# A change to a kernel

A Trainium2 kernel in raw Bass. Each change is traced through the code before it is run; then its result is given, and at the end why.

## The inputs

From the reference program:

~~~python
D_MODEL = 1024
BATCH = 1
SEQ = 512
DEPTH = 1
DEC_BATCH = 8
DEC_SEQ = 1
PAST_LEN = 2048
PAGE_SIZE = 128
N_META = 16
GLA_HEADS = 4
GLA_DK = 64
GLA_DV = 128
GLA_LOWRANK = 16
GLA_GATE_TAU = 16.0
GLA_CHUNK = 64
SWA_HEADS = 8
SWA_KV_HEADS = 2
SWA_HEAD_DIM = 64
SWA_GROUP = SWA_HEADS // SWA_KV_HEADS
WINDOW = 128
SWA_BLOCK = 128
NUM_BUCKETS = 32
MAX_DISTANCE = 128
N_EXPERTS = 32
TOP_K = 4
D_FF = 1024
SWIGLU_ALPHA = 1.702
SWIGLU_LIMIT = 7.0
MOE_BLOCK = 128
RMS_EPS = 1e-6
GLA_QK = GLA_HEADS * GLA_DK
GLA_V = GLA_HEADS * GLA_DV
SWA_Q = SWA_HEADS * SWA_HEAD_DIM
SWA_KV = SWA_KV_HEADS * SWA_HEAD_DIM
MIX_WIDTH = GLA_V + SWA_Q
IN_SIZES = (GLA_QK, GLA_QK, GLA_V, GLA_V, GLA_LOWRANK, SWA_Q, SWA_KV, SWA_KV)
D_IN = GLA_QK * 2 + GLA_V * 2 + GLA_LOWRANK + SWA_Q + SWA_KV * 2
kernel_name = "hymba_gla_swa_sink_moe_step"
_drawn_inputs = setup_inputs
def setup_inputs(seed: int = 0) -> dict:
    key = jax.random.key(seed)
    ks = iter(jax.random.split(key, 32))
    f32 = jnp.float32
    def nrm(shape, scale=1.0):
        return jax.random.normal(next(ks), shape, f32) * scale
    def gain(shape):
        return 1.0 + nrm(shape, 0.1)
    return {
        "x_prompt": nrm((BATCH, SEQ, D_MODEL)),
        "x_sample": nrm((DEC_BATCH, DEC_SEQ, D_MODEL)),
        "state_gla": nrm((DEPTH, DEC_BATCH, GLA_HEADS, GLA_DK, GLA_DV)),
        "cache_swa_k": nrm((DEPTH, DEC_BATCH, WINDOW, SWA_KV_HEADS, SWA_HEAD_DIM)),
        "cache_swa_v": nrm((DEPTH, DEC_BATCH, WINDOW, SWA_KV_HEADS, SWA_HEAD_DIM)),
        "meta_tokens": nrm((N_META, D_MODEL)),
        "rel_bias_table": nrm((NUM_BUCKETS, SWA_HEADS), 0.5),
        "g_mix": gain((DEPTH, D_MODEL)),
        "w_in": nrm((DEPTH, D_MODEL, D_IN), D_MODEL ** -0.5),
        "w_a_up": nrm((DEPTH, GLA_LOWRANK, GLA_QK), GLA_LOWRANK ** -0.5),
        "b_a": nrm((DEPTH, GLA_QK), 0.1),
        "g_gla_out": gain((DEPTH, GLA_DV)),
        "g_swa_out": gain((DEPTH, SWA_Q)),
        "attn_sinks": nrm((DEPTH, SWA_HEADS), 0.5),
        "w_out": nrm((DEPTH, MIX_WIDTH, D_MODEL), MIX_WIDTH ** -0.5),
        "g_ffn": gain((DEPTH, D_MODEL)),
        "w_router": nrm((DEPTH, D_MODEL, N_EXPERTS), D_MODEL ** -0.5),
        "b_router": nrm((DEPTH, N_EXPERTS), 0.01),
        "w_up": nrm((DEPTH, N_EXPERTS, D_MODEL, 2 * D_FF), D_MODEL ** -0.5),
        "b_up": nrm((DEPTH, N_EXPERTS, 2 * D_FF), 0.01),
        "w_down": nrm((DEPTH, N_EXPERTS, D_FF, D_MODEL), D_FF ** -0.5),
        "b_down": nrm((DEPTH, N_EXPERTS, D_MODEL), 0.01),
        "g_final": gain((D_MODEL,)),
    }
def setup_inputs(seed=0):
    import zlib
    import numpy as np
    out = dict(_drawn_inputs(seed))
    spreads = {}
    factors = {'attn_sinks': 8.0, 'b_up': 8.0, 'b_down': 8.0}
    for name, (base, spread) in spreads.items():
        noise = np.random.default_rng([zlib.crc32(name.encode()), seed]).standard_normal(out[name].shape)
        drawn = base * np.exp(spread * noise) if base else spread * noise
        out[name] = jnp.asarray(drawn.astype(out[name].dtype))
    for name, factor in factors.items():
        out[name] = (out[name] * factor).astype(out[name].dtype)
    return out
~~~

## The kernel

This version passes the check below. Parts that the changes do not touch are left out, as marked.

~~~python
import math
from contextlib import ExitStack
import concourse.bass as bass
from concourse import mybir
F32 = mybir.dt.float32
F32R = mybir.dt.float32r
BF16 = mybir.dt.bfloat16
I32 = mybir.dt.int32
U32 = mybir.dt.uint32
ALU = mybir.AluOpType
ACT = mybir.ActivationFunctionType
AX = mybir.AxisListType.X
P = 128
D = 1024
KT = D // P
SEQ, META, NS = 512, 16, 8
SMALL = META + NS
PT = SEQ // P
NTILE = PT + 1
T = SMALL + SEQ
HALF = T // 2
TOK = SEQ + NS
GH, DK, DV, LOWRANK, CHUNK = 4, 64, 128, 16, 64
QH, KVH, HD, WIN = 8, 2, 64, 128
NE, TOPK, FF = 32, 4, 1024
ALPHA, LIMIT, EPS, TAU = 1.702, 7.0, 1e-6, 16.0
# ... lines 27 to 36 left out
MAXBLK = NE + TOK * TOPK // SUB + 1
EARLY_TILES = PT
BLKS = MAXBLK + 3
# ... lines 40 to 42 left out
UNIT = 2048
COLS = D // 2 // 32
UPU, DNU = 8, 4
# ... lines 46 to 50 left out
NVEC = 2 * KT + 2
SLOT = [9, 11, 10, 5, 6, 0, 1, 2, 3, 4, 7, 8]
def moe_layer(nc, x_prompt, x_sample, state_gla, cache_k, cache_v, meta, bias_tab, g_mix, w_in, w_a_up, b_a,
# ... lines 54 to 62 left out
    with ExitStack() as ctx:
# ... lines 64 to 82 left out
        ident = keep("ident", [P, P])
# ... lines 84 to 102 left out
        R = Region(RAW0, SPL0)
        raw = R("raw", [P, UPB, UNIT])
        R = Region(SPL0, SPL0 + KT * T * 4)
# ... lines 106 to 114 left out
        R = Region(SPL0 + KT * T * 4, GV0)
# ... lines 116 to 132 left out
        R.at = max(R.at, ahead_at + AHEAD * UNIT * 4)
# ... lines 134 to 146 left out
        R = Region(RAW0, SPL0)
# ... lines 148 to 154 left out
        R = Region(SPL0, KEEP0)
# ... lines 156 to 166 left out
        B = Region(gla0 + 3 * 2 * T * 4, R.at)
# ... lines 168 to 175 left out
        B = Region(R.at, R.at + NTILE * KVH * HD * 4)
        own_pos_k = B("own_pos_k", [P, NTILE, TOPK, NE])
        lst = Region(R.at, B.at)("lst", [P, 3, BLKS])
        sv = R("sv", [P, NTILE, KVH * HD])
        B = Region(R.at, R.at + NS * 2 * DV * 4)
# ... lines 181 to 189 left out
        g_mixT, g_outT, b_aT = vecT[:, 0:KT], vecT[:, KT:2 * KT], vecT[:, 2 * KT:NVEC]
        b_col = R("b_col", [P, 1])
        sum_ident = R("sum_ident", [P, NE])
        vec_rows = R("vec_rows", [NVEC, P])
        stat = R("stat", [P, 16])
        sink_bc = R("sink_bc", [P, QH])
        sink_col = R("sink_col", [QH, 1])
        row_ok = R("row_ok", [SMALL, 1])
# ... lines 198 to 204 stand in the diff
        hot_sb = R("hot_sb", [BUCKETS, WIN])
        bias_s = R("bias_s", [QH, WIN])
        at_block.append(Region(chunk_at, R.at)("at_block3", [P, NTILE, BLKS]))
        norm = R("norm", [P, 48])
        soft = R("soft", [P, 4, QH])
# ... lines 210 to 214 left out
        B = Region(SPL0, SPL0 + KT * T * 4)
        a_gla = B("a_gla", [P, GH, P])
        B.at += UPU * SUB * 4
        blk_diag = B("blk_diag", [BLKS, 3, BLKS])
        lg_parts = B("lg_parts", [P, P])
        tables_at = B.at
        B = Region(gla0, gla0 + 3 * 2 * T * 4)
# ... lines 222 to 226 left out
        B = Region(RAW0, w_ab_end)
        w_out_sb = B("w_out_sb", [P, KT, D])
        xr = B("xr", [P, D])
        B = Region(w_c0, x_at)
        probs = B("probs", [P, QH, 2 * P])
        pT = B("pT", [P, 4, 4, P])
# ... lines 233 to 238 stand in the diff
        o_s = nc.alloc_sbuf_tensor_at("o_s", [QH, NS, P], F32, offset=base + x_at)
        sig_small = nc.alloc_sbuf_tensor_at("sig_small", [SMALL, GH * DV], F32, offset=base + x_at)
        B = Region(x_at + D * 4, SPL0)
# ... lines 242 to 251 left out
        mix_small = nc.alloc_sbuf_tensor_at("mix_small", [P, D], F32, offset=base + RAW0 + 11 * UNIT * 4)
        q_swa = B("q_swa", [P, NS, QH])
        var_small = B("var_small", [SMALL, D // 2])
        B = Region(tables_at, SPL0 + KT * T * 4)
# ... lines 256 to 274 left out
        ps = ctx.enter_context(nc.psum_tensor("ps", [P, 8, 512], F32))
        ld_x = [sem(f"ld_x{t}") for t in range(NTILE)]
        ld_win = [sem(f"ld_win_{c}") for c in "abcd"]
        ld_tables, ld_gmix, ld_small, ld_biases = sem("ld_tables"), sem("ld_gmix"), sem("ld_small"), sem("ld_biases")
        cols_made = sem("cols_made")
        ld_wout, ld_sample, ld_new_rows, ld_attn = sem("ld_wout"), sem("ld_sample"), sem("ld_new_rows"), sem("ld_attn")
# ... lines 281 to 294 left out
        ksT_psum, ksT_copied, s_score_psum, s_shifted, s_exp, s_probs = (
            sem("ksT_psum"), sem("ksT_copied"), sem("s_score_psum"), sem("s_shifted"), sem("s_exp"), sem("s_probs"))
        s_pT_psum, s_pT_copied, s_pv_psum, s_o_copied = sem("s_pT_psum"), sem("s_pT_copied"), sem("s_pv_psum"), sem("s_o_copied")
        score_psum, max_ready, exp_done, pT_psum, pT_copied, pv_psum, pv_copied = (
            sem("score_psum"), sem("max_ready"), sem("exp_done"), sem("pT_psum"), sem("pT_copied"), sem("pv_psum"), sem("pv_copied"))
        m_var, m_root, mix_ready, mixT_psum, mixT_ready, out_psum, small_made = (
            sem("m_var"), sem("m_root"), sem("mix_ready"), sem("mixT_psum"), sem("mixT_ready"), sem("out_psum"), sem("small_made"))
        x2_var, x2_root, h2_ready, h2_stored = sem("x2_var"), sem("x2_root"), sem("h2_ready"), sem("h2_stored")
        h2T_psum, h2T_ready, part_psum, part_copied, lg_psum, top_ready, gate_exp, routed = (
# ... lines 304 to 328 left out
        def bc(ap, axis, shape):
            return ap.unsqueeze(axis).to_broadcast(list(shape))
# ... lines 331 to 342 left out
        class Own:
            def __init__(self, eng, s, start=0):
                self.eng, self.s, self.start, self.n = eng, s, start, 0
            def step(self, ins):
                ins.then_inc(self.s, 1)
                self.n += 1
                return ins
            def settle(self):
                self.eng.wait_ge(self.s, self.start + self.n)
            def do(self, ins):
                self.step(ins)
                self.settle()
# ... lines 355 to 369 left out
        def expert(e, b):
            if isinstance(b, int) and b == 0:
                return 0
            at = slice(b, b + 1) if isinstance(b, int) else bass.ds(b, 1)
            return e.value_load(blk_row[0:1, at], min_val=0, max_val=NE - 1)
        def is_new(e, b):
            at = slice(BLKS + b, BLKS + b + 1) if isinstance(b, int) else bass.ds(b + BLKS, 1)
# ... lines 377 to 380 left out
        POS_BANK, ORDER_BANK, TABLE_AT = 4, 6, 2 * NE
# ... lines 382 to 389 left out
        def _(pool):
# ... lines 391 to 437 left out
            pool.memset(scan_keep[:, META:SMALL], 0.0).then_inc(scan_set, 1)
            pool.memset(scan_keep[:, SMALL:T:CHUNK], 0.0).then_inc(scan_set, 1)
            pool.wait_ge(rowp_psum, NROWP)
            made.do(pool.memset(zeros[:], 0.0))
            made.do(pool.memset(chosen[:, 0], 0.0))
            made.do(pool.memset(pT[:, 0], 0.0))
            made.do(pool.memset(pT[:, 2], 0.0))
            pool.drain().then_inc(mixer_left, 1)
            pool.wait_ge(mix_ready, 2 * PT + 1)
            pool.wait_ge(o_psum, NTILE)
            own.do(pool.memset(x_rows[:], 0.0))
            pool.sem_inc(y_free, 1)
            pool.wait_ge(h2_stored, 16 * EARLY_TILES)
            pool.wait_ge(slots_cleared, CLEARED)
# ... lines 452 to 500 left out
        def _(sp):
            def load_up(e, j, cond):
                src = w_up[0, column(e)].rearrange("a (p c) n -> c p (a n)", c=UPU)[j]
                if cond is None:
                    sp.dma_start(raw[:, SLOT[j], :], src).then_inc(landed[j], 16)
                else:
                    sp.sem_inc(weights_asked, 1)
                    sp.dma_start(raw[:, SLOT[j], :], src, cond=cond).then_inc(landed[j], 16)
            def load_ahead(e, j, cond):
                src = w_up[0, column(e)].rearrange("a (p c) n -> c p (a n)", c=UPU)[j]
                sp.dma_start(ahead[:, j, :], src, cond=cond).then_inc(ahead_landed, 16)
            def load_down(e, j, cond):
                src = w_down[0, column(e)].rearrange("a (p c r) n -> c p (a r n)", c=DNU, r=2)[j]
                if cond is None:
                    sp.dma_start(raw[:, SLOT[UPU + j], :], src).then_inc(landed[UPU + j], 16)
                else:
                    sp.sem_inc(weights_asked, 1)
                    sp.dma_start(raw[:, SLOT[UPU + j], :], src, cond=cond).then_inc(landed[UPU + j], 16)
            for j in range(UPB):
                sp.sem_inc(landed[j], 16)
            sp.dma_start(x_sb[0:META, 0, :], meta).then_inc(ld_x[0], 16)
            sp.dma_start(x_sb[META:SMALL, 0, :], x_sample.rearrange("b s d -> (b s) d")).then_inc(ld_x[0], 16)
            for i in range(PT):
                sp.dma_start(x_sb[:, 1 + i, :], x_prompt[0, P * i:P * i + P, :]).then_inc(ld_x[1 + i], 16)
            for c, (dst, c0, c1) in enumerate(((w_a_cols, GA, SV), (w_b_cols, 0, GV), (w_c_cols, GV, GA), (w_d_cols, SV, DIN))):
                sp.dma_start(dst[:], w_in[0, :, c0:c1].rearrange("(k p) n -> p k n", p=P)).then_inc(ld_win[c], 16)
# ... lines 527 to 533 left out
            for src, dst in ((cache_k, k_s), (cache_v, v_s)):
                for j0, j1 in ((0, WIN - 16), (WIN - 16, WIN - 1)):
                    sp.dma_start(dst[j0:j1, :, :], src[0, :, j0 + 1:j1 + 1].rearrange("b j g d -> j b (g d)")).then_inc(ld_sample, 16)
            sp.wait_ge(colp_psum, NCOLP)
            sp.dma_start(xr[0:META, :], meta).then_inc(ld_xr, 16)
            sp.dma_start(xr[META:SMALL, :], x_sample.rearrange("b s d -> (b s) d")).then_inc(ld_xr, 16)
            sp.wait_ge(sv_copied, 1)
            sp.dma_start(v_s[WIN - 1:WIN, :, :], sv[META:SMALL, 0, :]).then_inc(ld_new_rows, 16)
            sp.wait_ge(rowsT_copied, 1)
# ... lines 543 to 549 stand in the diff
            sp.dma_start(cv_s[0].rearrange("b j g d -> j b (g d)"), v_s[:]).then_inc(caches_stored, 16)
            sp.wait_ge(s_state_made, NS)
            sp.dma_start(st_s[0].rearrange("b (r h) k v -> (h k) b r v", h=2), states[:]).then_inc(outputs, 16)
            sp.wait_ge(s_o_copied, 1)
# ... lines 554 to 560 stand in the diff
            sp.wait_ge(skew_written, 16)
            skewed = bass.AP(tensor=skew_dram.tensor, offset=P - 1, ap=[[QH * 3 * P - 1, P], [3 * P, QH], [1, 2 * P]])
            sp.dma_start(bias_sb[:], skewed).then_inc(skew_read, 16)
            sp.wait_ge(rowp_psum, NROWP)
            sp.dma_start(g_ffn_bc[:], g_ffn[0:1, :].to_broadcast([P, D])).then_inc(ld_attn, 16)
            sp.dma_start(w_router_sb[:], w_router[0].rearrange("(k p) n -> p k n", p=P)).then_inc(ld_attn, 16)
            sp.wait_ge(consts, NCONST + 1)
            sp.dma_start(xn_dram[SEQ - P:SEQ, :].rearrange("p (h x) -> p h x", h=4),
                         bc(zeros[:], 1, [P, 4, 2 * P])).then_inc(slots_cleared, 16)
            sp.wait_ge(sv_copied, NTILE)
            sp.dma_start(cv_p[0, 0].rearrange("j g d -> j (g d)"), sv[:, NTILE - 1, :]).then_inc(outputs, 16)
            sp.wait_ge(state_made, 9)
            sp.dma_start(st_p[0, 0].rearrange("(r h) k v -> (h k) r v", h=2), gla_state[:, 8]).then_inc(outputs, 16)
            for t in range(NTILE):
                n, lo = (NS, META) if t == 0 else (P, 0)
                first = SEQ if t == 0 else P * (t - 1)
                if t == PT:
                    sp.wait_ge(mixT_psum, 2)
# ... lines 579 to 581 left out
                    sp.wait_ge(max_ready, PT)
                    load_up(0, 2, None)
                    sp.wait_ge(pv_psum, PT)
# ... lines 585 to 591 stand in the diff
                        load_up(0, j, None)
                sp.wait_ge(h2_ready, t + 1)
                if t == PT:
# ... lines 595 to 641 left out
            def load_last_down(e, j):
                src = w_down[0, column(e)].rearrange("a (p c r) n -> c p (a r n)", c=DNU, r=2)[j]
                sp.wait_ge(up_used, UPU * sent + (UPU + j + 1))
                sp.dma_start(raw[:, LAST_DOWN[j], :], src).then_inc(last_down_landed[j], 16)
# ... lines 646 to 665 left out
            for i, t in enumerate(LAST_ORDER):
                n, first_row, token = parts[t]
                dst = y_s.rearrange("b s d -> (b s) d") if t == 0 else y_p[0, token:token + n, :]
                sp.wait_ge(t_y, i + 1)
                sp.dma_start(dst, t_x2[t][first_row:first_row + n, :]).then_inc(t_stored, 16)
            sp.wait_ge(t_stored, 16 * NTILE)
        @block.scalar
        def _(act):
            own = Own(act, act_own)
            with nc.allow_non_contiguous_dma(reason="columns of small tables"):
                act.dma_start(tab_sb[:], bias_tab).then_inc(ld_tables, 16)
# ... lines 677 to 683 stand in the diff
                act.wait_ge(x_var, t + 1)
                act.activation(stat[0:r, 5 + t:6 + t], stat[0:r, t:t + 1], ACT.Sqrt).then_inc(x_root, 1)
                act.wait_ge(x_rstd, t + 1)
                act.activation(x_sb[0:r, t, :], x_sb[0:r, t, :], ACT.Copy, scale=stat[0:r, 10 + t:11 + t]).then_inc(hn_ready, 1)
            act.wait_ge(skew_psum, 1)
            for i in range(2):
                own.step(act.activation(skew_src[:, 4 * i:4 * i + 4, P:2 * P], ps[:, i, :].rearrange("p (h x) -> p h x", h=4), ACT.Copy))
# ... lines 691 to 694 left out
            with nc.allow_non_contiguous_dma(reason="columns of small tables"):
# ... lines 696 to 699 left out
                act.dma_start(sink_bc[:], sinks[0:1, :].to_broadcast([P, QH])).then_inc(ld_small, 16)
# ... lines 701 to 703 left out
            def copy_colp(n):
                name = COLP[n // 2][0]
                half = slice(HALF * (n % 2), HALF * (n % 2) + HALF)
                src = ps[:, n % 4, 0:HALF]
# ... lines 708 to 715 left out
                dst, func, kw = {
# ... lines 717 to 722 left out
                act.activation(dst, src, func, **kw).then_inc(colp_copied, 1)
# ... lines 724 to 729 left out
            act.activation(z_l[:], z_l[:], ACT.Ln, bias=1.0).then_inc(soft_ready, 1)
# ... lines 731 to 733 left out
            act.activation(e_pos[:], decay[:], ACT.Exp, scale=1.0 / TAU).then_inc(exps_ready, 1)
            act.activation(kd[:], decay[:], ACT.Exp, scale=-1.0 / TAU).then_inc(exps_ready, 1)
            act.activation(ks[:], ks[:], ACT.Exp, scale=1.0 / TAU).then_inc(exps_ready, 1)
            def small_roots():
# ... lines 738 to 748 stand in the diff
            act.wait_ge(cols_made, 3)
            for i in range(2):
                half = slice(GH * DV // 2 * i, GH * DV // 2 * (i + 1))
                own.step(act.activation(gv[0:SMALL, 0, half], ps[QUAD[i], 4, 0:256], ACT.Copy))
                own.step(act.activation(gate[0:SMALL, 0, half], ps[QUAD[2 + i], 4, 0:256], ACT.Copy))
# ... lines 754 to 762 left out
            def take_gv(t):
                act.wait_ge(rowp_psum, 3 * t)
                act.activation(gv[:, t, :], ps[:, 4 if t > 1 else 6, :], ACT.Copy).then_inc(gv_copied, 1)
# ... lines 766 to 768 left out
            def take_sv(t):
                act.wait_ge(rowp_psum, 3 * t + 2)
                act.activation(sv[:, t, :], ps[:, 6, 0:P], ACT.Copy).then_inc(sv_copied, 1)
# ... lines 772 to 774 left out
            for hf in range(2):
                act.wait_ge(ksT_psum, hf + 1)
                act.activation(kT_s[:, 4 * hf:4 * hf + 4, :], ps[:, hf, :].rearrange("p (b j) -> p b j", b=4),
                               ACT.Copy).then_inc(ksT_copied, 1)
# ... lines 779 to 787 left out
            def softmax(t):
                act.wait_ge(max_ready, t)
                w0 = P - META if t == 1 else 0
# ... lines 791 to 794 left out
            def move_pT(t, quarters=range(4)):
                for q in quarters:
                    g, part = q // 2, q % 2
# ... lines 798 to 813 left out
            def take_h2T(t):
                r = rows[t]
                for hf in range(2):
                    act.wait_ge(h2T_psum, 2 * t + hf + 1)
                    act.activation(mixT[:, 4 * hf:4 * hf + 4, 0:r],
                                   ps[:, 4 + hf, :].rearrange("p (k q) -> p k q", k=4)[:, :, 0:r], ACT.Copy).then_inc(h2T_ready, 1)
            def take_parts(t):
# ... lines 821 to 823 left out
                act.activation(lg_parts[:, 0:r], ps[:, 7, 0:r], ACT.Identity, bias=b_col[:]).then_inc(part_copied, 1)
            def gate_powers(t):
                r = rows[t]
                act.wait_ge(top_ready, t + 1)
                act.activation(norm[0:r, 32:36], top_v[0:r, 0:TOPK], ACT.Exp, bias=norm[0:r, 40:41],
                               accum_out=norm[0:r, 41:42]).then_inc(gate_exp, 1)
            def seed_up(b, banks):
                act.wait_ge(up_staged, b + 1)
                act.activation(ps[:, banks[0], :], bias_up[:, 0, :], ACT.Copy)
                act.activation(ps[:, banks[1], :], bias_up[:, 1, :], ACT.Copy).then_inc(up_seeded, 1)
            def take_turned(b, dst):
                for n, a in enumerate(TURN_ORDER[b]):
                    act.wait_ge(x0_psum, 2 * b + n + 1)
                    for h in range(2):
                        act.activation(dst[SUB * h:SUB * h + SUB, 4 * a:4 * a + 4], turned(b, a, h), ACT.Copy).then_inc(xT_ready, 4)
            for t in range(NTILE):
# ... lines 840 to 852 left out
                    move_pT(t + 1, (0,))
                x2_rms(t)
# ... lines 855 to 867 stand in the diff
                act.wait_ge(down_staged, b + 1)
                act.wait_ge(y_ready, b + 1)
                act.activation(ps[:, 2, :], bias_dn[:], ACT.Copy).then_inc(down_seeded, 1)
            def hold(b):
                act.wait_ge(gathered, 16 * b + 16)
                act.wait_ge(xT_ready, 16 * b)
                act.activation(x_hold[:], x_rows[:], ACT.Copy).then_inc(x_held, 1)
            def sigmoid(b):
                act.wait_ge(g_ready, b + 1)
                act.activation(act_s[:], act_g[:], ACT.Sigmoid, scale=ALPHA).then_inc(sigm_ready, 1)
            def y_out(b):
                act.wait_ge(dn_used, DNU * b + 3 * DNU)
                act.wait_ge(y_free, b + 1)
                act.activation(y_rows[:], ps[:, 2, :], ACT.Copy).then_inc(y_ready, 1)
# ... lines 882 to 941 left out
        def _(dve):
            own = Own(dve, dve_own)
            step, settle, do = own.step, own.settle, own.do
# ... lines 945 to 1034 left out
            def take_states(p):
                dve.wait_ge(kv_psum, p + 1)
                for c in ((0,) if p == 0 else (2 * p - 1, 2 * p)):
                    src = ps[:, state_bank(c), 0:256].rearrange("p (r v) -> p r v", r=2)
# ... lines 1039 to 1049 left out
            for b in range(NS):
                dve.wait_ge(outer_psum, b // 2 + 1)
                for r in range(2):
                    src = ps[:, b // 2, 256 * (b % 2) + P * r:256 * (b % 2) + P * r + P]
# ... lines 1054 to 1071 left out
            dve.tensor_tensor(p_s[:], p_s[:], bc(small_s[:, 3, :], 2, [QH, NS, WIN]), ALU.mult).then_inc(s_probs, 1)
            take_states(1)
            def mask_gla(t):
                dve.wait_ge(a_psum, t)
                for i in range(2):
                    dve.tensor_tensor(a_gla[:, i:GH:2, :], ps[:, 2 + i, 0:256].rearrange("p (h q) -> p h q", h=2),
                                      bc(same_chunk[:], 1, [P, 2, P]), ALU.mult).then_inc(a_masked, 1)
            def take_gla(t):
                r = rows[t]
                bank = 2 if t else 0
                dst = mix if t else mix_small
                dve.wait_ge(o_psum, t + 1)
                if t:
                    dve.wait_ge(mixT_psum, 2 * t)
# ... lines 1086 to 1088 left out
            def scores(t):
                w0 = P - META if t == 1 else 0
# ... lines 1091 to 1095 left out
                for i in range(4):
                    step(dve.tensor_tensor(probs[:, 2 * i:2 * i + 2, w0:2 * P],
                                           ps[:, i, :].rearrange("p (h j) -> p h j", h=2)[:, :, w0:2 * P],
                                           bias_sb[:, 2 * i:2 * i + 2, w0:2 * P], ALU.add))
                settle()
                do(dve.tensor_reduce(soft[:, 0, :], probs[:, :, w0:2 * P], AX, ALU.max))
                do(dve.tensor_tensor(soft[:, 0, :], soft[:, 0, :], sink_bc[:], ALU.max))
                step(dve.tensor_scalar(soft[:, 1, :], soft[:, 0, :], -1.0, None, ALU.mult))
# ... lines 1104 to 1121 stand in the diff
                src = mix if t else mix_small
                dve.wait_ge(o_copied, 2 * t + 2)
                do(dve.tensor_tensor(scratch, src[0:r, 0:D // 2], src[0:r, 0:D // 2], ALU.mult))
                do(dve.tensor_reduce(norm[0:r, 0:4], scratch.rearrange("p (h v) -> p h v", h=GH), AX, ALU.add))
                if t:
                    do(dve.tensor_scalar(norm[:, 0:4], norm[:, 0:4], 1.0 / DV, EPS, ALU.mult, ALU.add))
                    dve.sem_inc(m_var, 1)
            def small_variances():
                src = mix_small[0:SMALL, D // 2:D]
                do(dve.tensor_tensor_reduce(var_small[:], src, src, 1.0, 0.0, ALU.mult, ALU.add, norm[0:SMALL, 4:5]))
                step(dve.tensor_scalar(norm[0:SMALL, 0:4], norm[0:SMALL, 0:4], 1.0 / DV, EPS, ALU.mult, ALU.add))
# ... lines 1133 to 1144 stand in the diff
                for h in range(GH):
                    m = mix[:, DV * h:DV * h + DV]
                    step(dve.scalar_tensor_tensor(m, m, norm[:, 16 + h:17 + h], gate[:, t, DV * h:DV * h + DV], ALU.mult, ALU.mult))
                settle()
# ... lines 1149 to 1157 stand in the diff
                for h in range(GH):
                    m = mix_small[0:SMALL, DV * h:DV * h + DV]
                    step(dve.scalar_tensor_tensor(m, m, norm[0:SMALL, 16 + h:17 + h], gate[0:SMALL, 0, DV * h:DV * h + DV],
                                                  ALU.mult, ALU.mult))
                m = mix_small[0:SMALL, D // 2:D]
                step(dve.tensor_scalar(m, m, norm[0:SMALL, 20:21], None, ALU.mult))
                settle()
                dve.sem_inc(mix_ready, 1)
            def take_mixT(t, halves):
                r = rows[t]
                for hf in halves:
                    dve.wait_ge(mixT_psum, 2 * t + hf + 1)
                    if t:
                        dve.wait_ge(part_psum, t)
                    dve.tensor_tensor(mixT[:, 4 * hf:4 * hf + 4, 0:r],
                                      ps[:, 4 + hf, :].rearrange("p (k q) -> p k q", k=4)[:, :, 0:r],
                                      bc(g_outT[:, 4 * hf:4 * hf + 4], 2, [P, 4, r]), ALU.mult).then_inc(mixT_ready, 1)
            def residual(t):
# ... lines 1176 to 1188 left out
                dve.sem_inc(x2_var, 1)
# ... lines 1190 to 1204 left out
            def route_experts(t):
                r = rows[t]
                of = chosen[0:r, t]
# ... lines 1208 to 1261 left out
            dve.tensor_copy(pT_s[:], ps[:, 2, 0:NS * QH].rearrange("p (b h) -> p b h", b=NS)).then_inc(s_pT_copied, 1)
            do(dve.memset(mix_small[0:SMALL, D // 2:D], 0.0))
            dve.wait_ge(s_pv_psum, 1)
            dve.tensor_copy(o_s[:], ps[0:QH, 2:4, :].rearrange("p a (b x) -> p (a b) x", b=4)).then_inc(s_o_copied, 1)
            take_states(2)
            take_gates(3)
            dve.wait_ge(o_moved, 16 * QH)
            small_variances()
            make_small_mix()
            take_states(3)
# ... lines 1272 to 1311 stand in the diff
            choose(PT)
            route_experts(PT)
# ... lines 1314 to 1515 left out
            step, do, settle = own.step, own.do, own.settle
# ... lines 1517 to 1566 left out
        def _(pe):
            mm = nc.tensor.matmul
            pe.wait_ge(ld_tables, 32)
            for h in range(QH):
                mm(ps[:, h // 4, P * (h % 4):P * (h % 4) + P], tab_sb[:, h:h + 1].to_broadcast([BUCKETS, P]), hot_sb[:],
# ... lines 1572 to 1578 stand in the diff
                pe.wait_ge(hn_ready, t + 1)
                for hf in range(2):
                    n = 2 * t + hf
# ... lines 1582 to 1589 left out
            def column_product(n):
# ... lines 1591 to 1598 left out
                if name == "ga":
                    for k in range(KT):
                        part = slice(32 * (k % 4), 32 * (k % 4) + 32)
# ... lines 1602 to 1639 left out
            def state_products(p):
# ... lines 1641 to 1644 left out
                for c in ((0,) if p == 0 else (2 * p - 1, 2 * p)):
                    t, r0, n = (0, 0, META) if c == 0 else (p, CHUNK * ((c - 1) % 2), CHUNK)
                    for h in range(GH):
                        part, pair = head(h)
# ... lines 1649 to 1669 left out
            for b in range(NS):
                for h in range(GH):
                    part, pair = head(h)
                    at = 256 * (b % 2) + DV * pair
# ... lines 1674 to 1692 left out
            for h in range(GH):
                part, pair = head(h)
# ... lines 1695 to 1699 left out
            pe.wait_ge(s_probs, 1)
# ... lines 1701 to 1717 left out
            def score(t):
                if t == 1:
# ... lines 1720 to 1726 stand in the diff
                    g = h // 4
                    half = slice(HD * g, HD * g + HD)
                    q = sqT[half, h % 4, a:z]
                    dst = ps[:, h // 2, 256 * (h % 2):256 * (h % 2) + 256]
                    if t == 1:
                        mm(dst[:, P - META:P], q, skT[half, 0:META], start=True, stop=True)
# ... lines 1733 to 1736 left out
            def gla_weights(t):
                pe.wait_ge(max_ready, t)
                a, z = cols[t]
                for h in range(GH):
                    part, pair = head(h)
# ... lines 1742 to 1746 left out
            def gla(t):
# ... lines 1748 to 1753 left out
                for pair in range(2):
# ... lines 1755 to 1757 left out
                    for odd, c in ((0, 0), (1, 1), (0, 1), (1, 0)):
                        part = slice(DK * odd, DK * odd + DK)
# ... lines 1760 to 1763 left out
            def attend(t):
                def turn(g):
                    for part in range(2):
                        q = 4 * (t - 1) + 2 * g + part
                        c0, n = (P - META, META) if t == 1 and part == 0 else (P * part, P)
                        if g:
                            pe.wait_ge(pT_copied, q - 1)
# ... lines 1771 to 1792 stand in the diff
                    pe.wait_ge(mix_ready, 1)
                    pe.wait_ge(gv_copied, NTILE)
                    pe.wait_ge(gate_made, NTILE)
                    pe.wait_ge(state_made, 9)
                    for hf in range(2):
                        for k in range(4):
# ... lines 1799 to 1805 stand in the diff
                        for i in range(4):
                            ins = mm(ps[32 * i:32 * i + SMALL, 6, 0:256], mixT[:, k, 0:r], w_out_sb[:, k, 256 * i:256 * i + 256],
                                     start=(k == 0), stop=(k == KT - 1))
# ... lines 1809 to 1816 stand in the diff
                        gla_weights(t + 1)
                    pe.wait_ge(mixT_ready, 2 * t + k // 4 + 1)
                    for n in range(2):
                        if k == 0 and n == 1:
                            pe.wait_ge(top_ready, t)
# ... lines 1822 to 1837 stand in the diff
                out(1, 0)
                pe.wait_ge(top_ready, PT)
                out(0, 1)
                early_positions()
                out(1, 1)
                out(2, 0)
# ... lines 1844 to 1850 stand in the diff
                mark_written(FIRST_BANKS)
                out(4, 1)
# ... lines 1853 to 1866 left out
            def router(t):
                r = rows[t]
                for k in range(KT):
                    pe.wait_ge(h2T_ready, 2 * t + k // 4 + 1)
# ... lines 1871 to 1877 left out
            def early_positions():
                pe.wait_ge(routed, EARLY_TILES)
                for t in range(EARLY_TILES + 1):
                    dst = ps[:, 0, t:t + 1]
# ... lines 1882 to 1927 left out
            for t in range(PT):
                mix_out(t)
                gla(t + 1)
                attend(t + 1)
                turn_h2(t)
# ... lines 1933 to 1939 stand in the diff
            first_up(1)
            first_half(2, 0)
# ... lines 1942 to 1957 left out
            for t in range(NTILE + 1):
                dst = ps[:, POS_BANK, NE * t:NE * t + NE]
# ... lines 1960 to 1971 left out
            pe.wait_ge(order_made, 1)
            mm(ps[:, ORDER_BANK, 0:NE], ones_f[0:NE, :], blocks_ahead[:], start=True, stop=True).then_inc(order_psum, 1)
# ... lines 1974 to 1980 stand in the diff
                pe.wait_ge(xT_ready, 16 * b + 16)
                for j in range(UPU):
# ... lines 1983 to 2119 left out
~~~

## The check

Each version is built for the chip and then run in the instruction-level simulator with its race detector on. The run must end, and the outputs must be finite and agree with the reference within bounds. A version can fail by a data race, a semaphore race, a deadlock, NaN or inf, wrong values, a read of memory that it has not written, or a refusal by the build. The simulator fills memory that was never written with NaN and refuses most reads of bytes that still belong to an earlier tile.

## Change 1, to the kernel above

~~~diff
--- before.py
+++ after.py
@@ -198,7 +198,7 @@
         pidx = R("pidx", [P, 1])
         before = R("before", [P, P], BF16)
         ones_b = R("ones_b", [P, P], BF16)
-        ones_f = R("ones_f", [BLKS, P])
+        ones_f = R("ones_f", [P, P])
         chunk_at = R.at
         same_chunk = R("same_chunk", [P, P])
         tab_sb = R("tab_sb", [BUCKETS, QH])
@@ -233,6 +233,8 @@
         mix = B("mix", [P, D])
         mixT = B("mixT", [P, KT, P])
         h2 = B("h2", [P, D])
+        oT, rstd, eps_col = mix[:, D // 2:D].rearrange("p (h q) -> p h q", h=4), mix[:, 0:P], norm[:, 44:45]
+        oT_sq = pT[:, 3]
         g_ffn_bc = B("g_ffn_bc", [P, D])
         w_router_sb = B("w_router_sb", [P, KT, NE])
         p_s = nc.alloc_sbuf_tensor_at("p_s", [QH, NS, WIN], F32, offset=base + x_at)
@@ -543,7 +545,11 @@
             sp.dma_start(k_s[WIN - 1:WIN, :, :], sk_rows_s[META:SMALL, :]).then_inc(ld_new_rows, 16)
             sp.dma_start(ck_p[0, 0].rearrange("j g d -> j (g d)"), ck_rows[:]).then_inc(outputs, 16)
             sp.wait_ge(outer_psum, NS // 2)
-            sp.dma_start(w_out_sb[:], w_out[0].rearrange("(k p) n -> p k n", p=P)).then_inc(ld_wout, 16)
+            sp.dma_start(w_out_sb[:, 0:GH, :], w_out[0][0:D // 2].rearrange("(k p) n -> p k n", p=P)).then_inc(ld_wout, 16)
+            for g in range(KVH):
+                of = slice(D // 2 + 4 * HD * g, D // 2 + 4 * HD * g + 4 * HD)
+                sp.dma_start(w_out_sb[HD * g:HD * g + HD, GH:KT, :],
+                             w_out[0][of].rearrange("(h x) n -> x h n", x=HD)).then_inc(ld_wout, 16)
             sp.wait_ge(ld_sample, LOADED_SAMPLE)
             sp.wait_ge(ld_new_rows, 32)
             sp.dma_start(ck_s[0].rearrange("b j g d -> j b (g d)"), k_s[:]).then_inc(caches_stored, 16)
@@ -554,7 +560,8 @@
             for g in range(KVH):
                 for hh in range(4):
                     h = 4 * g + hh
-                    sp.dma_start(mix_small[META:SMALL, D // 2 + HD * h:D // 2 + HD * h + HD],
+                    at = D // 2 + P * hh + HD * g
+                    sp.dma_start(mix_small[META:SMALL, at:at + HD],
                                  o_s[h:h + 1, :, HD * g:HD * g + HD]).then_inc(o_moved, 16)
             sp.wait_ge(s_pv_psum, 1)
             sp.wait_ge(caches_stored, 32)
@@ -585,7 +592,7 @@
                     load_up(0, 3, None)
                     for j in range(AHEAD):
                         load_ahead(1, j, None)
-                    sp.wait_ge(mixT_psum, 2 * NTILE)
+                    sp.wait_ge(mixT_ready, 2 * NTILE)
                     load_up(0, 4, None)
                     sp.wait_ge(out_psum, NTILE)
                     for j in range(5, UPU):
@@ -677,7 +684,9 @@
                 act.dma_start(hot_sb[:], bucket_hot).then_inc(ld_tables, 16)
                 act.dma_start(vec_rows[0:KT, :], g_mix[0].rearrange("(k p) -> k p", p=P)).then_inc(ld_gmix, 16)
                 act.dma_start(vec_rows[KT:KT + GH, :], g_gla[0:1, :].to_broadcast([GH, P])).then_inc(ld_gmix, 16)
-                act.dma_start(vec_rows[KT + GH:2 * KT, :], g_swa[0].rearrange("(k p) -> k p", p=P)).then_inc(ld_gmix, 16)
+                for g in range(KVH):
+                    act.dma_start(vec_rows[KT + GH:2 * KT, HD * g:HD * g + HD],
+                                  g_swa[0][4 * HD * g:4 * HD * g + 4 * HD].rearrange("(h x) -> h x", x=HD)).then_inc(ld_gmix, 16)
                 act.dma_start(vec_rows[2 * KT:NVEC, :], b_a[0].rearrange("(k p) -> k p", p=P)).then_inc(ld_gmix, 16)
             for t in range(NTILE):
                 r = rows[t]
@@ -738,11 +747,17 @@
                 act.wait_ge(m_var, 1)
                 act.activation(norm[0:SMALL, 8:13], norm[0:SMALL, 0:5], ACT.Sqrt).then_inc(m_root, 1)
             def gla_roots(t):
-                act.wait_ge(m_var, 2 * t)
+                act.wait_ge(m_var, t + 1)
                 act.activation(norm[:, 8:12], norm[:, 0:4], ACT.Sqrt).then_inc(m_root, 1)
             def swa_root(t):
-                act.wait_ge(m_var, 2 * t + 1)
-                act.activation(norm[:, 12:13], norm[:, 4:5], ACT.Sqrt).then_inc(m_root, 1)
+                act.wait_ge(mixT_psum, 2 * t + 2)
+                act.activation(rstd, ps[:, 5, 0:P], ACT.Sqrt, scale=1.0 / (QH * HD), bias=eps_col).then_inc(m_root, 1)
+            def take_attention(t):
+                act.wait_ge(pv_psum, t)
+                act.activation(oT_sq, ps[:, 6, :].rearrange("p (h q) -> p h q", h=4), ACT.Square)
+                for i in range(4):
+                    ins = act.activation(oT[:, i, :], ps[:, 6, P * i:P * i + P], ACT.Copy, scale=g_outT[:, GH + i:GH + i + 1])
+                ins.then_inc(pv_copied, 1)
             def roots_ahead():
                 act.activation(norm[0:1, 47:48], ident[0:1, 0:1], ACT.Sqrt)
             act.wait_ge(rowp_psum, 2)
@@ -855,13 +870,12 @@
                 if 0 < t < PT:
                     move_pT(t + 1, (1, 2, 3))
                 if t < PT:
+                    take_attention(t + 1)
                     gla_roots(t + 1)
-                if t < PT - 1:
-                    swa_root(t + 1)
                 take_h2T(t)
                 take_parts(t)
-                if t == PT - 1:
-                    swa_root(PT)
+                if t < PT:
+                    swa_root(t + 1)
                 gate_powers(t)
             act.drain().then_inc(mixer_left, 1)
             def seed_down(b):
@@ -1104,18 +1118,14 @@
                 step(dve.tensor_tensor(soft[:, 3, :], sink_bc[:], soft[:, 0, :], ALU.subtract))
                 settle()
                 dve.sem_inc(max_ready, 1)
-            def take_attention(t):
+            def scale_probs(t):
+                w0 = P - META if t == 1 else 0
                 dve.wait_ge(exp_done, (QH + 1) * t)
                 do(dve.tensor_tensor(soft[:, 0, :], soft[:, 2, :], soft[:, 3, :], ALU.add))
                 do(dve.reciprocal(soft[:, 0, :], soft[:, 0, :]))
-                dve.wait_ge(pv_psum, t)
                 for g in range(KVH):
-                    step(dve.tensor_tensor(
-                        mix[:, D // 2 + 256 * g:D // 2 + 256 * g + 256].rearrange("p (h x) -> p h x", h=4),
-                        ps[:, g, :].rearrange("p (h x) -> p h x", h=4)[:, :, HD * g:HD * g + HD],
-                        bc(soft[:, 0, 4 * g:4 * g + 4], 2, [P, 4, HD]), ALU.mult))
-                settle()
-                dve.sem_inc(pv_copied, 1)
+                    of = probs[:, 4 * g:4 * g + 4, w0:2 * P]
+                    dve.tensor_tensor(of, of, bc(soft[:, 0, 4 * g:4 * g + 4], 2, [P, 4, 2 * P - w0]), ALU.mult).then_inc(s_probs, 1)
             def gla_variance(t):
                 r = rows[t]
                 scratch = a_gla[0:r].rearrange("p h q -> p (h q)") if t else var_small[:]
@@ -1133,12 +1143,6 @@
                 step(dve.tensor_scalar(norm[0:SMALL, 4:5], norm[0:SMALL, 4:5], 1.0 / (QH * HD), EPS, ALU.mult, ALU.add))
                 settle()
                 dve.sem_inc(m_var, 1)
-            def swa_variance():
-                src = mix[:, D // 2:D]
-                do(dve.tensor_tensor_reduce(a_gla[:].rearrange("p h q -> p (h q)"), src, src, 1.0, 0.0, ALU.mult, ALU.add,
-                                            norm[:, 4:5]))
-                do(dve.tensor_scalar(norm[:, 4:5], norm[:, 4:5], 1.0 / (QH * HD), EPS, ALU.mult, ALU.add))
-                dve.sem_inc(m_var, 1)
             def make_gla_mix(t):
                 dve.wait_ge(m_root, 2 * t)
                 do(dve.reciprocal(norm[:, 16:20], norm[:, 8:12]))
@@ -1149,9 +1153,8 @@
                 dve.sem_inc(mix_ready, 1)
             def make_swa_mix(t):
                 dve.wait_ge(m_root, 2 * t + 1)
-                do(dve.reciprocal(norm[:, 20:21], norm[:, 12:13]))
-                do(dve.tensor_scalar(mix[:, D // 2:D], mix[:, D // 2:D], norm[:, 20:21], None, ALU.mult))
-                dve.sem_inc(mix_ready, 1)
+                do(dve.reciprocal(rstd, rstd))
+                dve.tensor_tensor(mixT[:, GH:KT, :], oT, bc(rstd, 1, [P, 4, P]), ALU.mult).then_inc(mixT_ready, 1)
             def make_small_mix():
                 dve.wait_ge(m_root, 1)
                 do(dve.reciprocal(norm[0:SMALL, 16:21], norm[0:SMALL, 8:13]))
@@ -1272,40 +1275,37 @@
             take_gates(4)
             take_states(4)
             step(dve.tensor_reduce(sum_ident[:], ident[:].rearrange("p (i e) -> p e i", e=NE), AX, ALU.add))
+            step(dve.memset(eps_col, EPS))
             take_mixT(0, (0, 1))
             scores(1)
             mask_gla(1)
             take_gla(1)
             gla_variance(1)
+            scale_probs(1)
             for t in range(PT - 1):
                 residual(t)
                 if t:
                     take_gla(t + 1)
                     gla_variance(t + 1)
-                take_attention(t + 1)
-                swa_variance()
                 make_gla_mix(t + 1)
-                make_swa_mix(t + 1)
                 take_mixT(t + 1, (0,))
                 choose(t)
-                take_mixT(t + 1, (1,))
+                make_swa_mix(t + 1)
                 scores(t + 2)
                 route_experts(t)
                 route_gates(t)
                 mask_gla(t + 2)
+                scale_probs(t + 2)
             residual(PT - 1)
             take_gla(PT)
             gla_variance(PT)
             make_gla_mix(PT)
-            take_attention(PT)
             take_mixT(PT, (0,))
             choose(PT - 1)
             route_experts(PT - 1)
             early_list()
-            swa_variance()
+            make_swa_mix(PT)
             indices(0)
-            make_swa_mix(PT)
-            take_mixT(PT, (1,))
             route_gates(PT - 1)
             stage_first()
             residual(PT)
@@ -1572,7 +1572,7 @@
                    start=True, stop=True)
             mm(ps[0:QH, 2, 0:WIN], tab_sb[:], hot_sb[:], start=True, stop=True).then_inc(skew_psum, 1)
             pe.wait_ge(consts, 1)
-            pe.wait_ge(ld_gmix, 64)
+            pe.wait_ge(ld_gmix, 5 * 16)
             pe.transpose(ps[:, 3, 0:NVEC], vec_rows[:], ident[0:NVEC, 0:NVEC]).then_inc(vec_psum, 1)
             for t in range(NTILE):
                 r = rows[t]
@@ -1720,7 +1720,6 @@
                     pe.wait_ge(s_o_copied, 1)
                     pe.wait_ge(o_copied, 2)
                 else:
-                    pe.wait_ge(pv_copied, t - 1)
                     pe.wait_ge(o_copied, 2 * t)
                 a, z = cols[t]
                 for h in (0, 4, 1, 5, 2, 6, 3, 7):
@@ -1771,22 +1770,27 @@
                         for i in range(4):
                             ins = pe.transpose(ps[0:n, 4 + part, P * i:P * i + P], probs[:, 4 * g + i, c0:c0 + n], ident[:])
                         ins.then_inc(pT_psum, 1)
-                def weigh(g):
-                    pe.wait_ge(pT_copied, 4 * (t - 1) + 2 * g + 2)
-                    for i in range(4):
-                        dst = ps[:, g, P * i:P * i + P]
-                        mm(dst, pT[:, 2 * g, i, :], sv[:, t - 1, :], start=True, stop=False)
-                        ins = mm(dst, pT[:, 2 * g + 1, i, :], sv[:, t, :], start=False, stop=True)
-                    return ins
-                pe.wait_ge(exp_done, (QH + 1) * t)
+                pe.wait_ge(s_probs, 2 * t)
                 turn(0)
                 if t == 1:
                     unread(1)
+                pe.wait_ge(s_probs, 2 * t + 1)
                 turn(1)
                 if t == 1:
                     unread(1)
-                weigh(0)
-                weigh(1).then_inc(pv_psum, 1)
+                pe.wait_ge(pT_copied, 4 * t)
+                pe.wait_ge(x2_var, t)
+                for part in range(2):
+                    for g in range(KVH):
+                        ins = mm(ps[HD * g:HD * g + HD, 6, :], sv[:, t - 1 + part, HD * g:HD * g + HD],
+                                 pT[:, 2 * g + part].rearrange("p h q -> p (h q)"), start=(part == 0), stop=(part == 1))
+                ins.then_inc(pv_psum, 1)
+            def sum_squares(t):
+                pe.wait_ge(pv_copied, t)
+                pe.wait_ge(h2T_ready, 2 * t)
+                for i in range(4):
+                    ins = mm(ps[:, 5, 0:P], ones_f[:], oT_sq[:, i, :], start=(i == 0), stop=(i == 3))
+                ins.then_inc(mixT_psum, 1)
             def mix_out(t):
                 r = rows[t]
                 if t == 0:
@@ -1799,7 +1803,7 @@
                             ins = pe.transpose(ps[:, 4 + hf, P * k:P * k + r], mix_small[0:r, P * (4 * hf + k):P * (4 * hf + k + 1)],
                                                ident[0:r, 0:r])
                         ins.then_inc(mixT_psum, 1)
-                    pe.wait_ge(ld_wout, 16)
+                    pe.wait_ge(ld_wout, 3 * 16)
                     pe.wait_ge(sv_copied, NTILE)
                     for k in range(KT):
                         pe.wait_ge(mixT_ready, k // 4 + 1)
@@ -1809,8 +1813,8 @@
                     ins.then_inc(out_psum, 1)
                     gla_weights(1)
                     return
-                turn_mix(t, 0)
-                turn_mix(t, 1)
+                turn_mix(t)
+                sum_squares(t)
                 sum_parts(t - 1)
                 for k in range(KT):
                     if k == 5:
@@ -1822,16 +1826,17 @@
                         ins = mm(ps[0:r, 6 + n, :], mixT[:, k, 0:r], w_out_sb[:, k, 512 * n:512 * n + 512], start=(k == 0),
                                  stop=(k == KT - 1))
                 ins.then_inc(out_psum, 1)
-            def turn_mix(t, hf):
-                pe.wait_ge(mix_ready, 2 * t + hf)
-                pe.wait_ge(h2T_ready, 2 * t - 1 + hf)
+            def turn_mix(t):
+                pe.wait_ge(mix_ready, t + 1)
+                pe.wait_ge(h2T_ready, 2 * t - 1)
                 for k in range(4):
-                    ins = pe.transpose(ps[:, 4 + hf, P * k:P * k + P], mix[:, P * (4 * hf + k):P * (4 * hf + k + 1)], ident[:])
+                    ins = pe.transpose(ps[:, 4, P * k:P * k + P], mix[:, P * k:P * k + P], ident[:])
                 ins.then_inc(mixT_psum, 1)
             def last_mix_out():
                 def out(k, n):
                     return mm(ps[:, 6 + n, :], mixT[:, k, :], w_out_sb[:, k, 512 * n:512 * n + 512], start=(k == 0),
                               stop=(k == KT - 1))
+                sum_squares(PT)
                 sum_parts(PT - 1)
                 pe.wait_ge(mixT_ready, 2 * PT + 1)
                 out(0, 0)
@@ -1844,7 +1849,6 @@
                 find(0, EARLY_TILES)
                 out(2, 1)
                 out(3, 0)
-                turn_mix(PT, 1)
                 out(3, 1)
                 pe.wait_ge(mixT_ready, 2 * PT + 2)
                 out(4, 0)
@@ -1933,7 +1937,7 @@
                 if t + 2 < NTILE:
                     score(t + 2)
                 if t == PT - 1:
-                    turn_mix(PT, 0)
+                    turn_mix(PT)
                 router(t)
             last_mix_out()
             first_up(0)
@@ -1974,7 +1978,7 @@
             first_up(7)
             def table():
                 pe.wait_ge(over_made, 1)
-                mm(ps[:, ORDER_BANK, TABLE_AT:TABLE_AT + 3 * BLKS], ones_f[:], blk_diag[:].rearrange("p a b -> p (a b)"), start=True,
+                mm(ps[:, ORDER_BANK, TABLE_AT:TABLE_AT + 3 * BLKS], ones_f[0:BLKS, :], blk_diag[:].rearrange("p a b -> p (a b)"), start=True,
                    stop=True).then_inc(over_psum, 1)
             def up(b):
                 pe.wait_ge(up_seeded, b + 1)
~~~

### Trace

1. Hunks in order.
 - `ones_f` goes from [BLKS, P] to [P, P].
 - New views: `oT` = mix[:, 512:1024], `rstd` = mix[:, 0:128], `eps_col` = norm[:, 44:45], `oT_sq` = pT[:, 3].
 - SP: `w_out_sb` loads in three DMAs with rows permuted; `o_s` goes to new columns of `mix_small`; the wait before `load_up(0, 4)` becomes `mixT_ready, 2 * NTILE`.
 - ACT: `g_swa` loads in two DMAs; `gla_roots`, `swa_root` get new waits; `take_attention` moves to ACT (bank 6).
 - DVE: `scale_probs` (s_probs) replaces its `take_attention`; `swa_variance` is removed; `make_swa_mix` writes mixT and increments `mixT_ready`; the main order changes.
 - PE: `ld_gmix` 80; the pv_copied wait is dropped in `score`; attend is transposed into bank 6; `sum_squares` uses bank 5; `ld_wout` 48; `turn_mix` does one half; `table` uses `ones_f[0:BLKS, :]`.

2. Sizes and load counts. `ones_f` keeps P*4 bytes per partition, so no offset moves. The line that fills it is left out. ld_gmix: g_mix, g_gla, two g_swa, b_a give 5 DMAs, 80, matching `5 * 16`. ld_wout: one plus two, 48, matching `3 * 16`.

3. Is the channel permutation consistent? The attend output is partition 64g+x, column 128*i+q for head 4g+i. `w_out_sb[HD*g..., GH:KT]` puts row 512+256g+64h+x at partition 64g+x, k = 4+h. `vec_rows[KT+GH+h, 64g+x]` is g_swa[256g+64h+x], so g_outT column GH+i matches. For the small rows, at = 512+128*hh+64g gives k = 4+hh, partition 64g+x. All four agree.

4. s_probs is shared with the small softmax, which increments it once. After `scale_probs(t)` it stands at 1+2t. Does `turn(0)` at 2t see group 0? At t=1 it waits for 2: one small plus group 0. `turn(1)` waits for 3. At t=4 the values are 8 and 9. The increments are all from DVE, in FIFO order; correct.

5. Bank 6 in `attend(t)`. Output partitions 64g..64g+63 cover quadrants 0-1 or 2-3, so each start clears only its own group's bits, as the Trainium skill's PSUM page says zero regions are bank × written quadrants. The earlier tenant, the projection of tile t-1, is read by `residual(t-1)` or before it, and `pe.wait_ge(x2_var, t)` covers it: residual(0) makes 1 at t=1. The next writer, `mix_out(t)`, passes `pe.wait_ge(pv_copied, t)` in `sum_squares` first. `score` no longer needs pv_copied, since banks 0 and 1 no longer hold attention.

6. Bank 5. `sum_squares(t)` waits `h2T_ready, 2 * t`, so tile t-1's h2 transposes are taken. Its value is read by `swa_root(t)`. `attend(t+1)` rewrites bank 5 after `s_probs, 2*(t+1)`, which DVE makes after `make_swa_mix(t)`, which waited `m_root, 2 * t + 1`. Closed.

7. `oT_sq` in pT[:, 3]. ACT writes it after pv_psum t, when PE has finished weighing with it. The next `move_pT` of quarter 3 needs pT_psum from `turn(1)` of attend(t+1), which PE issues after `sum_squares(t)`. The skill's TensorE page states matmuls complete in program order, so the read is over.

8. `rstd` over mix[:, 0:128]. `swa_root(t)` waits `mixT_psum, 2 * t + 2`; the increment 2t+1 is `turn_mix(t)`, which read those columns earlier on PE. The next `take_gla`, of tile t+1, waits for `o_psum` t+2, which PE makes in `gla(t+1)` after `mix_out(t)` waited for `mixT_ready` 2t+2, the increment on the last read of `rstd` in `make_swa_mix(t)`; its copy lines are left out. `oT` is rewritten by ACT after pv_psum t+1, which PE reaches only after waiting mixT_ready 2t+2 in `mix_out(t)`. `eps_col` is set with `step` and settled inside `scores(1)` before max_ready. Other users of norm column 44 are in left-out lines, if any.

9. mixT upper half. `make_swa_mix(t)` writes mixT[:, 4:8] where ACT had put h2T for router(t-1). `take_mixT(t, (0,))` precedes it on DVE and waits part_psum t. mixT_ready totals: 2 for tile 0, then 2 per tile, 10 at the end, so SP's `2 * NTILE` is met.

10. m_var: small 1, then one per `gla_variance(t)`, so t+1, as `gla_roots` asks. m_root: small 1, gla 2, swa 3 for tile 1; at tile 4, 8 and 9. `make_gla_mix` waits 2t and `make_swa_mix` waits 2t+1. Consistent. mixT_psum: 2 for tile 0, then `turn_mix` and `sum_squares`, 2 per tile.

11. mix_ready. Before the change: `make_small_mix` 1, `make_gla_mix` 4, `make_swa_mix` 4, in total 9. The new `make_swa_mix` ends with `dve.tensor_tensor(mixT[:, GH:KT, :], ...).then_inc(mixT_ready, 1)`; its `dve.sem_inc(mix_ready, 1)` is deleted. The total is now 1 + 4 = 5. `turn_mix` was adapted: `pe.wait_ge(mix_ready, t + 1)` asks 5 at t=4. Who else waits on it?

12. Pool does: `pool.wait_ge(mix_ready, 2 * PT + 1)`, with PT = 4, asks 9. No hunk of the diff reaches that line; the hunks go from the aliases straight to the SP DMAs. Can another increment supply the missing four? The old count met 9 exactly from the three printed sources, and the diff adds no mix_ready increment. A left-out increment elsewhere would be surplus to a matched sum; none is shown. So Pool stops at 5 of 9.

13. What hangs on it? After the wait come `own.do(pool.memset(x_rows[:], 0.0))` and `pool.sem_inc(y_free, 1)`. ACT's `y_out` waits `y_free, b + 1`, and the x_rows work on Pool follows the same point. Pool has one instruction stream, so nothing later on it runs. The block cannot end.

14. Could something else stop the run earlier? The other engines' mixer loop: ACT `swa_root(t+1)` needs PE `mix_out(t+1)`, which needs `make_gla_mix(t+1)`; DVE's `choose(t)` needs `sum_parts(t)`, issued after `sum_squares(t+1)`, which needs pv_copied and h2T, both given earlier on ACT. `gate_powers(t)` comes after the root and needs `choose(t)`, which does not need the root. No cycle there. The softmax placement in the ACT loop is in left-out lines.

15. Weighing. Steps 3 to 10 show the new buffers, banks and layouts ordered on the printed lines. The unaltered Pool wait is certain on every schedule: 5 increments against 9. The build may accept it, and the simulator would then find Pool waiting for ever with ACT and the MoE stage behind it. The forecast is a deadlock, with a race in unseen lines a small second possibility.

Verdict before the run: it deadlocks (chance of passing: 3 in 100).

### Result

The version deadlocked.

~~~text
DeadlockException: Deadlock detected!
simulate(): machine quiescent with 30 timeline(s) still parked — deadlock:
  core 0 I-1530: parked on SemWait { wait: SyncWait { sync_type: semaphore, id: 229, ant_name: Some("x0_psum"), wait_mode: sem_ge_imm, wait_value: Some(1), wait_reg: None }, receive_overhead_ns: 4 }
  core 0 I-2320: parked on SemWait { wait: SyncWait { sync_type: semaphore, id: 183, ant_name: Some("out_psum"), wait_mode: sem_ge_imm, wait_value: Some(5), wait_reg: None }, receive_overhead_ns: 7 }
  core 0 I-290: parked on SemWait { wait: SyncWait { sync_type: semaphore, id: 180, ant_name: Some("mix_ready"), wait_mode: sem_ge_imm, wait_value: Some(9), wait_reg: None }, receive_overhead_ns: 8 }
  core 0 I-4231: parked on SemWait { wait: SyncWait { sync_type: semaphore, id: 222, ant_name: Some("gathered"), wait_mode: sem_ge_imm, wait_value: Some(16), wait_reg: None }, receive_overhead_ns: 29 }
[cut]
~~~

## Trying a fix

Steps 11 and 12 found this: the parked `SemWait` on `mix_ready` with value 9 is Pool's `2 * PT + 1`, while five increments remain. The repair can supply the event that the fifth `make_swa_mix` marked. `mixT_ready` at `2 * NTILE` marks it; `PT + 1` would precede `sum_squares(PT)`. The message is cut.

~~~diff
--- before.py
+++ after.py
@@ -446,5 +446,5 @@
             made.do(pool.memset(pT[:, 2], 0.0))
             pool.drain().then_inc(mixer_left, 1)
-            pool.wait_ge(mix_ready, 2 * PT + 1)
+            pool.wait_ge(mixT_ready, 2 * NTILE)
             pool.wait_ge(o_psum, NTILE)
             own.do(pool.memset(x_rows[:], 0.0))
~~~

The ten `mixT_ready` increments all come from DVE, and the tenth follows `m_root` 9 and thus `sum_squares(PT)`. Nothing printed on that path needs Pool's later work, and the last reads of `oT`, `rstd` and `oT_sq` are over when Pool resumes. The parked `x0_psum`, `out_psum` and `gathered` waits likely follow from Pool. The risk is a race in the expert stage, which the hang hid. Chance of passing: 77 in 100.

The patched version passed the check.

The run confirms that Pool's stale wait was the fault and that `mixT_ready` at `2 * NTILE` cures it (not run on a chip). One slip of the try shows in the code: "the fifth `make_swa_mix`" should be the fourth, since it runs for tiles 1 to `PT`. Pool again resumes after `make_swa_mix(PT)`, as before the change. Whether an earlier point would do rests on where `x_rows` lies, in left-out lines. The fill of `ones_f` was not tested alone.

## Why change 1 failed

A semaphore wait above the total of all increments never ends; this follows from the code and the message. The Trainium skill's page on hangs lists unsatisfiable semaphore waits as a cause, so a chip would hang too (not run). Before the change the last `make_swa_mix` supplied the final increment that Pool counted, so the wait both ended and placed the memset of `x_rows` after DVE had made that tile's mix.

The trace in hindsight. The forecast was right, and by the real cause. Steps 11 and 12 decided it, and both hold. So do the other recounts: `ld_gmix` 80, `ld_wout` 48, `s_probs` 8 and 9 at tile 4, `m_root` 8 and 9, `mixT_ready` 10.

Step 13 named `y_free` among what lies behind the wait. The printed part of the message also shows stops on `x0_psum`, `gathered` and `out_psum`; their path from Pool is in left-out lines. Steps 2, 8 and 14 set aside left-out lines: the fill of `ones_f`, other users of norm column 44, and the softmax placement. The patched version, with only the Pool wait altered, passed with all three as they stand, which settles them for the simulator.

To carry over. When a change removes increments of a semaphore or moves them to another, recount the old semaphore's total and compare it with every remaining wait on it, on engines the diff does not touch as well. Then choose the new wait by what the code behind it must come after; the event that the old count marked is the first candidate.
